# A change to a kernel

A Trainium2 kernel in raw Bass. Each change is traced through the code before it is run; then its result is given, and at the end why.

## The inputs

From the reference program:

~~~python
D_MODEL = 1024
BATCH = 1
SEQ = 256
DEPTH = 1
HEAD_DIM = 64
N_HEADS_MOBA = 8
N_HEADS_SB = 8
MOBA_WIDTH = N_HEADS_MOBA * HEAD_DIM
SB_WIDTH = N_HEADS_SB * HEAD_DIM
N_BRANCHES = 2
IN_WIDTH = 3 * MOBA_WIDTH + 3 * SB_WIDTH + N_BRANCHES * D_MODEL
MOBA_BLOCK = 256
MOBA_TOPK = 3
MOBA_Q_CHUNK = 16
SB_Q_BLOCK = 128
D_FF = 2816
CONV_WIDTH = 3
REL_BUCKETS = 32
REL_MAX_DIST = 128
NORM_EPS = 1e-6
NEG_INF = -1e30
DEPTH_2 = 2
GRID_W = 64
CTX_LEN = 256
EPS = 1e-6
A_WIDTH = D_MODEL // 2
A_CONV_W = 31
B_GROUPS = 4
B_WIDTH = D_MODEL // 2
B_GROUP_DIM = B_WIDTH // B_GROUPS
C_WIDTH = D_MODEL // 2
C_CONV_W = 3
N_Q_HEADS = (D_MODEL // 2) // HEAD_DIM
N_KV_HEADS = max(N_Q_HEADS // 4, 1)
Q_GROUP = N_Q_HEADS // N_KV_HEADS
ATT_WIDTH = N_Q_HEADS * HEAD_DIM
KV_WIDTH = N_KV_HEADS * HEAD_DIM
WINDOW = 128
BLOCK = 128
ROPE_BASE = 10000.0
NEG_INF_2 = -1e30
EVEN_IN = 3 * A_WIDTH + 2 * B_WIDTH
EVEN_MIX = A_WIDTH + B_WIDTH
ODD_MIX = C_WIDTH + ATT_WIDTH
def setup_inputs(seed=0):
    out = dict(first_inputs(seed))
    for name, value in second_inputs(seed + 1).items():
        if name != "x":
            out[name + "_2"] = value
    return out
def setup_inputs(seed=0):
    import zlib
    import numpy as np
    out = dict(_drawn_inputs(seed))
    spreads = {}
    factors = {'b_conv': 4.628,
     'ctx_2': 16.248,
     'c_ctx_2': 7.575,
     'e_norm_2': 8.0,
     'e_b_mod_2': 5.238,
     'e_a_conv_b_2': 8.0,
     'e_a_ln_g_2': 8.0,
     'e_a_ln_b_2': 8.0,
     'e_a_pw_b_2': 8.0,
     'o_norm_2': 7.673,
     'o_b_mod_2': 3.637,
     'o_sink_2': 8.0,
     'final_norm_2': 8.43}
    for name, (base, spread) in spreads.items():
        noise = np.random.default_rng([zlib.crc32(name.encode()), seed]).standard_normal(out[name].shape)
        drawn = base * np.exp(spread * noise) if base else spread * noise
        out[name] = __import__('jax').numpy.asarray(drawn.astype(out[name].dtype))
    for name, factor in factors.items():
        out[name] = (out[name] * factor).astype(out[name].dtype)
    return out
~~~

## The kernel

This version passes the check below. Parts that the changes do not touch are left out, as marked.

~~~python
import numpy as np
from contextlib import ExitStack
import concourse.bass as bass
from concourse import mybir
F32 = mybir.dt.float32
F32R = mybir.dt.float32r
BF16 = mybir.dt.bfloat16
ALU = mybir.AluOpType
ACT = mybir.ActivationFunctionType
AX_X = mybir.AxisListType.X
P = 128
T = 256
D = 1024
# ... lines 14 to 16 left out
FF_STEPS = 11
# ... lines 18 to 24 left out
LIN_QKV, LIN_GATE, LIN_BR, LIN_OUT, LIN_FFN = 0, 12, 20, 24, 28
LIN_EIN = LIN_FFN + 3 * FF_STEPS
LIN_PW = LIN_EIN + 10
LIN_EOUT = LIN_PW + 1
LIN_OIN = LIN_EOUT + 4
LIN_OOUT = LIN_OIN + 13
N_LIN = LIN_OOUT + 4
W_PAIRS = 8
MOD_FIRST = 8
N_MOD = 48
LIN_OPEN = 1
# ... lines 36 to 46 stand in the diff
    return LIN_FFN + (4 + 3 * c if c < FF_STEPS - 3 else 22 + c)
def stream_order():
    order = [("lin", 0)] + [("mod", m) for m in range(MOD_FIRST)]
    m = MOD_FIRST
    for j in range(LIN_BR + 3):
        order += [("lin", j)] if j else []
        n = int(j % 3 == 2) if j < LIN_GATE else 0 if j == LIN_GATE else 2 if j < LIN_BR - 1 else 1
        order += [("mod", m + k) for k in range(n)]
# ... lines 55 to 65 stand in the diff
    assert m == N_MOD
    return order
ORDER = stream_order()
RAW_OF_LIN = [0] * N_LIN
RAW_OF_MOD = [0] * N_MOD
for _r, (_kind, _n) in enumerate(ORDER):
    (RAW_OF_LIN if _kind == "lin" else RAW_OF_MOD)[_n] = _r
VEC_SIZES = [("mod_bias", 4 * N_MOD), ("g_mix", 8), ("g_ffn", 8), ("g_final", 8),
             ("e_norm", 8), ("o_norm", 8), ("final_norm", 8), ("w_conv", 132), ("b_conv", 44),
             ("a_conv_w", 124), ("a_conv_b", 4), ("ln_g", 4), ("ln_b", 4), ("pw_b", 4),
             ("o_conv", 12), ("sink", 8)]
VEC = {}
_at = 0
for _n, _s in VEC_SIZES:
    VEC[_n] = _at
    _at += _s
N_VEC = _at
C0 = {"ident": 0, "ones": 128}
# ... lines 84 to 89 left out
def build(nc, xs_d, cond_d, vec_d, rel_d, w_d, fw_d, c0_d, c1_d, c2_d, c3_d, diff_d, out_d):
    ctx = ExitStack()
    with ctx:
# ... lines 93 to 95 left out
        def sem(name):
            if name not in sems:
                sems[name] = ctx.enter_context(nc.semaphore(name))
            return sems[name]
# ... lines 100 to 107 left out
        vec = sb("vec", [P, N_VEC])
# ... lines 109 to 117 left out
        arena = sb("arena", [P, 10496])
        att = sb("att", [P, 7 * 384])
        rstd = sb("rstd", [P, 2 * T])
        bank = [ctx.enter_context(nc.psum_tensor(f"bank{i}", [P, 512], F32)) for i in range(4)]
        wide = ctx.enter_context(nc.psum_tensor("wide", [P, 4, 512], F32))
# ... lines 123 to 127 left out
        norm_tmp = att[:, 0:2048].rearrange("p (k n) -> p k n", n=T)
        gain_sq = arena[:, 4096:6144].rearrange("p (k n) -> p k n", n=T)
        rstd2 = arena[:, 6144:6400]
# ... lines 131 to 135 left out
        prob, sb_t, sb_r, sb_e = (att[:, 384 * i:384 * (i + 1)] for i in range(4))
        pt = [att[:, 384 * 4:384 * 5], att[:, 384 * 5:384 * 6]]
        aw = att[:, 384 * 6:384 * 7]
        mix = arena[:, 0:2048]
        mix2 = arena[:, 2048:3072]
        cv = arena[:, 3072:3584].rearrange("p (t n) -> p t n", n=T)
        cg = arena[:, 3584:4096].rearrange("p (t n) -> p t n", n=T)
        gain_rows = arena[:, 6400:7424].rearrange("p (k n) -> p k n", n=P)
        last_x = gain_sq
        def ffn_g(c):
            if c == FF_STEPS - 2:
                return h_hi[:, 0:2, T:2 * T], h_lo[:, 0:2, T:2 * T]
            return g_hi[:, :, :], g_lo[:, :, :]
        cos_l = consts[:, 0:512].rearrange("p (l n) -> p l n", n=T)
        sin_l = consts[:, 512:1024].rearrange("p (l n) -> p l n", n=T)
# ... lines 151 to 158 stand in the diff
        ln_tmp = arena[:, 0:2048].rearrange("p (t n) -> p t n", n=512)
# ... lines 160 to 166 stand in the diff
        k_raw = arena[:, 2560:2816]
        v_tok = arena[:, 3072:3584].rearrange("p (t n) -> p t n", n=P)
        rot_tmp = arena[:, 3584:4608]
        ccx = arena[:, 4608:4608 + 4 * 258].rearrange("p (t n) -> p t n", n=258)
        cb = arena[:, 5696:6720].rearrange("p (t n) -> p t n", n=T)
        cg_ag = arena[:, 6720:8768].rearrange("p (t n) -> p t n", n=T)
        y_c = arena[:, 0:1024].rearrange("p (t n) -> p t n", n=T)
        c3 = arena[:, 9472:9472 + N_C3]
        rope_cos, rope_sin, swap, band = c3[:, 0:256], c3[:, 256:512], c3[:, 512:640], c3[:, 640:896]
        w_prob = [[att[:, 1024 * n + 512 * b:1024 * n + 512 * (b + 1)] for b in range(2)] for n in range(2)]
        w_pt = [[consts[:, 1024 * n + 512 * b:1024 * n + 512 * (b + 1)] for b in range(2)] for n in range(2)]
        ident16, band16 = mask16[:, 0:P], mask16[:, P:3 * P]
        def col(name, i):
            return vec[:, bass.ds(VEC[name] + i, 1)]
        def modc(m, t, v=0):
# ... lines 182 to 193 stand in the diff
            return modv[:, 4 * base:4 * base + 16].rearrange("p (k v) -> p k v", v=2)[:, :, v]
        class Steps:
            def __init__(self, eng, name):
                self.eng, self.sem, self.base = eng, sem(name), 0
            def mark(self, ins):
                self.base += 1
                ins.then_inc(self.sem, 1)
# ... lines 201 to 216 left out
        def _(sp):
            def load(r, slot, freed=None):
                if freed is not None:
                    sp.wait_ge(sem("lo_done" if freed[0] == "lin" else "mod_done"), freed[1] + 1)
                src = w_d[bass.ds(r, 1), :, :].rearrange("a p n -> (a p) n")
                sp.dma_start(raw[:, slot, :], src).then_inc(sem(f"arrived{slot}"), 16)
# ... lines 223 to 235 left out
        def _(pool):
            pool.memset(zeros[:, :], 0.0).then_inc(sem("zeros_set"), 1)
            for h in range(NH):
                pool.wait_ge(sem("sb_ln"), h + 1)
                pool.wait_ge(sem("sb_relu"), h + 1)
                nc.gpsimd.tensor_tensor(sb_r, sb_r, sb_t, ALU.add).then_inc(sem("sb_sum"), 1)
                pool.wait_ge(sem("sb_sum"), h + 1)
                nc.gpsimd.tensor_tensor(sb_r, sb_r, past, ALU.mult).then_inc(sem("sb_kept"), 1)
            def product(c):
                pool.wait_ge(sem("gelu_done"), c + 1)
                pool.wait_ge(sem("value_conv"), c + 1)
                nc.gpsimd.tensor_tensor(cv, cv, cg, ALU.mult).then_inc(sem("ffn_mult"), 1)
                pool.wait_ge(sem("g_hi_done"), c + 1)
                hi, lo = ffn_g(c)
                nc.gpsimd.tensor_tensor(lo, cv, hi.bitcast(F32), ALU.subtract).then_inc(sem("g_lo_done"), 1)
# ... lines 251 to 270 stand in the diff
                nc.gpsimd.tensor_tensor(y_b[:, g, :], y_b[:, g, :], sgate[:, 4 + g, :], ALU.mult).then_inc(sem("y_b"), 1)
        @block.scalar
        def _(act):
            me = Steps(act, "act_steps")
# ... lines 275 to 279 left out
            act.dma_start(vec[:, :], vec_d).then_inc(sem("vec_loaded"), 16)
            def split(j, slot=None, rslot=None, arrived=None):
# ... lines 282 to 288 left out
                    act.wait_ge(sem("lin_done"), LIN_OPEN + j - (SPL - 1))
                nc.scalar.copy(w_hi[:, slot, :], raw[:, rslot, :]).then_inc(sem("hi_done"), 1)
# ... lines 291 to 301 left out
            def rstd_of(name):
# ... lines 303 to 307 left out
                nc.scalar.activation(out, out, ACT.Exp, scale=-0.5).then_inc(sem("rstd_ready"), 1)
            def shift_hi(name):
                n, s, _, (sh, v), before = NORMS[name]
                for k in range(KT):
                    act.wait_ge(sem("normed"), before + k + 1)
                    nc.scalar.activation(h_hi[:, k, s * T:(s + 1) * T], norm_tmp[:, k, :], ACT.Identity,
                                         bias=shift_col(sh, k, v), scale=1.0).then_inc(sem("norm_hi"), 1)
            eps_col = small[:, 63:64]
            eps2_col = small[:, 59:60]
            EPS_AP = eps_col
# ... lines 318 to 321 left out
            nc.scalar.copy(urow, bank[3][0:8, 0:384]).then_inc(sem("bias_row_out"), 1)
# ... lines 323 to 344 left out
                    act.wait_ge(sem("lin_done"), LIN_OPEN + j + 1)
# ... lines 346 to 394 left out
                    act.wait_ge(sem("lin_done"), LIN_OPEN + j + 1)
                    nc.scalar.copy(gate[:, 512 * h:512 * (h + 1)], bank[j % 2][:, :]).then_inc(sem("gate_evac"), 1)
            act.wait_ge(sem("pv_done"), NH)
            nc.scalar.copy(h_hi[:, 3::4, T:2 * T], wide[:, 3, :].rearrange("p (a n) -> p a n", a=2)).then_inc(sem("att_hi"), 1)
# ... lines 399 to 427 left out
            def conv_first(which, dst, c, src=None):
                for t in range(2):
                    tile = 2 * c + t + (22 if which else 0)
                    nc.scalar.activation(dst[:, t, :], (src or bank[which])[:, t * T:(t + 1) * T], ACT.Identity,
                                         bias=col("b_conv", tile), scale=col("w_conv", 88 + tile)).then_inc(sem("tap2"), 1)
# ... lines 433 to 435 left out
                act.wait_ge(sem("lin_done"), LIN_OPEN + j + 1)
# ... lines 437 to 442 left out
                act.wait_ge(sem("lin_done"), LIN_OPEN + j + 1)
                conv_first(1, cg, c)
            def product_hi(c):
# ... lines 446 to 448 left out
                if 0 < c < FF_STEPS - 2:
                    act.wait_ge(sem("lin_done"), LIN_OPEN + ffn_down(c - 1) + 1)
                elif c == FF_STEPS - 1:
                    act.wait_ge(sem("lin_done"), LIN_OPEN + ffn_down(c - 2) + 1)
                nc.scalar.copy(ffn_g(c)[0], cv).then_inc(sem("g_hi_done"), 1)
            act.wait_ge(sem("gain_col"), 2)
            for k in range(KT):
                nc.scalar.activation(gain_rows[:, k, :], c0[:, C0["ones"]:C0["ones"] + P], ACT.Copy,
                                     scale=gain_col[:, k:k + 1]).then_inc(sem("gain_rows"), 1)
# ... lines 458 to 470 left out
            me.mark(nc.scalar.activation(rstd2, bank[3][:, 0:T], ACT.Ln, bias=eps2_col, scale=1.0 / D))
            me.wait()
            nc.scalar.activation(rstd2, rstd2, ACT.Exp, scale=-0.5).then_inc(sem("rstd_ready"), 1)
            shift_hi("even_x")
            act.wait_ge(sem("final_sum"), 1)
            me.mark(nc.scalar.activation(rstd[:, 0:T], bank[2][:, 0:T], ACT.Ln, bias=EPS_AP, scale=1.0 / D))
            me.wait()
            nc.scalar.activation(rstd[:, 0:T], rstd[:, 0:T], ACT.Exp, scale=-0.5).then_inc(sem("final_rstd"), 1)
            shift_hi("even_ctx")
            act.wait_ge(sem("fold_done"), 1)
            nc.scalar.copy(fold[:, :, 0, :], bank[0][:, :].rearrange("p (g n) -> p g n", g=4)).then_inc(sem("fold_ready"), 1)
            nc.scalar.copy(fold[:, :, 1, :], bank[1][:, :].rearrange("p (g n) -> p g n", g=4)).then_inc(sem("fold_ready"), 1)
# ... lines 483 to 485 left out
            def fourier_evac(g):
                for s in range(2):
                    act.wait_ge(sem("four_a"), 2 * g + s + 1)
                    if g:
                        act.wait_ge(sem("four_b"), g)
                    nc.scalar.copy(four[s], bank[2 * s][:, :]).then_inc(sem("four_ready"), 1)
# ... lines 492 to 523 stand in the diff
                else:
# ... lines 525 to 544 stand in the diff
                    act.wait_ge(sem("ln_scaled"), t + 1)
                    me.mark(nc.scalar.activation(conv[:, t, :], conv[:, t, :], ACT.Silu, bias=col("ln_b", t),
                                                 scale=col("ln_g", t)))
                    silu_at.append(me.value())
# ... lines 549 to 557 stand in the diff
                act.wait_ge(sem("y_b"), t + 1)
                nc.scalar.copy(h_hi[:, t, :], y_b[:, t, :]).then_inc(sem("y_hi"), 1)
            act.wait_ge(sem("u_lo"), 4)
            act.dma_start(c3, c3_d).then_inc(sem("c3_loaded"), 16)
            load_ln_exp()
# ... lines 563 to 565 left out
            for i in range(4):
                split(LIN_EOUT + i + 2)
# ... lines 568 to 572 left out
            split(LIN_OIN + 2)
# ... lines 574 to 577 left out
            for i in range(3):
                j = LIN_OIN + i
                if i:
                    split(j + 2)
                act.wait_ge(sem("lin_done"), LIN_OPEN + j + 1)
                if i < 2:
                    nc.scalar.copy(q_raw[:, 512 * i:512 * (i + 1)], wide[:, i, :]).then_inc(sem("q_raw"), 1)
                else:
                    nc.scalar.copy(k_raw, wide[:, 2, 0:T]).then_inc(sem("q_raw"), 1)
                    nc.scalar.copy(k_all[:, T:2 * T], wide[:, 2, T:2 * T]).then_inc(sem("kv_evac"), 1)
                    nc.scalar.copy(v_tok, wide[:, 3, :].rearrange("p (t n) -> p t n", n=P)).then_inc(sem("kv_evac"), 1)
            act.wait_ge(sem("c0_loaded"), 16)
            nc.scalar.copy(ident16, c0[:, C0["ident"]:C0["ident"] + P]).then_inc(sem("mask16_set"), 1)
            act.wait_ge(sem("c3_loaded"), 16)
            nc.scalar.copy(band16, band).then_inc(sem("mask16_set"), 1)
            def window_pt(p):
                for b in range(2):
# ... lines 595 to 597 left out
                    nc.scalar.copy(w_pt[p % 2][b], bank[2 + b][:, :]).then_inc(sem("wpt_ready"), 1)
            def oin_evac(c):
                act.wait_ge(sem("lin_done"), LIN_OPEN + LIN_OIN + 3 + c + 1)
                src = wide[:, c % 2, :].rearrange("p (t n) -> p t n", n=T)
                if c < 4:
                    ins = nc.scalar.copy(ccx[:, c:c + 2, 1:1 + T], src)
                elif c < 6:
                    ins = nc.scalar.copy(cb[:, 2 * c - 8:2 * c - 6, :], src)
                elif c < 8:
                    ins = nc.scalar.copy(cg_ag[:, 2 * (c - 6):2 * (c - 6) + 2, :], src)
                else:
                    ins = nc.scalar.activation(cg_ag[:, 2 * (c - 6):2 * (c - 6) + 2, :], src, ACT.Silu)
                ins.then_inc(sem("oin_evac"), 1)
# ... lines 611 to 632 left out
            nc.scalar.copy(h_hi[:, 0:4, T:2 * T], y_c).then_inc(sem("yo_hi"), 1)
# ... lines 634 to 643 left out
            for k in range(KT):
                act.wait_ge(sem("oout_evac"), k + 1)
                square("last", k)
                nc.scalar.activation(last_x[:, k, :], xs[:, k, 0:T], ACT.Copy,
                                     scale=col("final_norm", k)).then_inc(sem("last_scaled"), 1)
            rstd_of("last")
        @block.vector
        def _(dve):
            me = Steps(dve, "dve_steps")
            def mod(m, rslot, arrived, j, slot, both=None):
                if both is None:
                    both = E_SC <= m < O_GT
# ... lines 656 to 660 left out
                    dve.wait_ge(sem("lin_done"), LIN_OPEN + j - (SPL - 1))
# ... lines 662 to 699 left out
            def mod_bias(m0, m1):
# ... lines 701 to 703 left out
                dst, bias = modv[:, a:b], vec[:, VEC["mod_bias"] + a:VEC["mod_bias"] + b]
                if one:
                    dst, bias = (z.rearrange("p (c v) -> p c v", v=2)[:, :, 0] for z in (dst, bias))
# ... lines 707 to 747 left out
            for h in range(NH + 1):
# ... lines 749 to 776 left out
                nc.vector.tensor_scalar(prob[:, 128:384], prob[:, 128:384], small[:, 7:8], None,
                                        ALU.mult).then_inc(sem("prob_ready"), 1)
                split(j + 2, done=1)
            dve.wait_ge(sem("att_hi"), 4)
            nc.vector.tensor_tensor(h_lo[:, 3::4, T:2 * T], wide[:, 3, :].rearrange("p (a n) -> p a n", a=2),
                                    h_hi[:, 3::4, T:2 * T].bitcast(F32), ALU.subtract).then_inc(sem("att_lo"), 1)
            mod_bias(8, 20)
            coefficients(8, "g_ffn", mod_row(ADA_SC_F, 0))
            for i in range(4):
                split(LIN_BR + i + 2)
                n, two = i // 2, i % 2
                dve.wait_ge(sem("lin_done"), LIN_OPEN + LIN_BR + i + 1)
                if i == 0:
                    dve.wait_ge(sem("gates_ready"), 1)
                src = wide[:, 2 * two:2 * two + 2, :].rearrange("p b n -> p (b n)")
                g = gate[:, 2048 * two + 1024 * n:2048 * two + 1024 * (n + 1)]
                m = mix[:, 1024 * n:1024 * (n + 1)]
                if not two:
                    nc.vector.tensor_tensor(m, src, g, ALU.mult).then_inc(sem("br_evac"), 1)
                else:
                    if n:
                        dve.wait_ge(sem("mixed"), n)
                    nc.vector.tensor_tensor(mix2, src, g, ALU.mult).then_inc(sem("br_evac"), 1)
                    dve.wait_ge(sem("br_evac"), i + 1)
                    nc.vector.tensor_tensor(m, m, mix2, ALU.add).then_inc(sem("mixed"), 1)
                    dve.wait_ge(sem("mixed_hi"), n + 1)
                    nc.vector.tensor_tensor(h_lo[:, 4 * n:4 * n + 4, 0:T], m.rearrange("p (k n) -> p k n", n=T),
                                            h_hi[:, 4 * n:4 * n + 4, 0:T].bitcast(F32),
                                            ALU.subtract).then_inc(sem("mixed_lo"), 1)
            for i in range(4):
                split(LIN_OUT + i + 2)
                if i < 3:
                    dve.wait_ge(sem("lin_done"), LIN_OPEN + LIN_OUT + i + 1)
                for t in range(2):
# ... lines 811 to 814 left out
                        dve.wait_ge(sem("lin_done"), LIN_OPEN + LIN_OUT + 4)
                    src = halves(bank[i % 2])[t] if k < 7 else bank[0][:, 0:T]
                    nc.vector.scalar_tensor_tensor(xs[:, k, 0:T], src, shift_col(ADA_GT_M, k),
                                                   xs[:, k, 0:T], ALU.mult, ALU.add).then_inc(sem("out_evac"), 1)
            norm("ffn", 2)
            def conv_taps(which, dst, c, src=None):
                src = src or bank[which]
# ... lines 822 to 827 left out
                for t in range(2):
                    tile = 2 * c + t + (22 if which else 0)
                    ins = nc.vector.scalar_tensor_tensor(dst[:, t, 2:T], src[:, t * T:(t + 1) * T - 2],
# ... lines 831 to 833 left out
                ins.then_inc(sem("gate_conv" if which else "value_conv"), 1)
            nc.vector.tensor_tensor(gain_col, vec[:, VEC["g_final"]:VEC["g_final"] + 8], vec[:, VEC["g_final"]:VEC["g_final"] + 8],
                                    ALU.mult).then_inc(sem("gain_col"), 1)
            dve.wait_ge(sem("gain_col"), 1)
            nc.vector.tensor_scalar(gain_col, gain_col, EPS, None, ALU.add).then_inc(sem("gain_col"), 1)
            for c in range(FF_STEPS):
                split(ffn_up(c) + 2)
                conv_taps(0, cv, c, bank[2] if c == 0 else None)
                split(ffn_up(c) + 3)
                conv_taps(1, cg, c)
                if 0 < c < FF_STEPS - 2 or c == FF_STEPS - 1:
                    split(ffn_down(c - 1 if c < FF_STEPS - 2 else c - 2) + 2)
            split(ffn_down(FF_STEPS - 2) + 2)
# ... lines 847 to 850 left out
            split(ffn_down(FF_STEPS - 1) + 2)
            dve.wait_ge(sem("coef_ready"), 3)
            nc.vector.tensor_tensor(coef[:, 16:24], coef[:, 16:24], vec[:, VEC["g_final"]:VEC["g_final"] + 8],
                                    ALU.mult).then_inc(sem("coef_ready"), 1)
            for k in range(KT):
                if k % 2 == 0:
                    if k < 6:
                        dve.wait_ge(sem("down_bank"), k // 2 + 1)
                    else:
                        dve.wait_ge(sem("lin_done"), LIN_OPEN + LIN_EIN)
                nc.vector.scalar_tensor_tensor(xs[:, k, 0:T], wide[:, k // 2, (k % 2) * T:(k % 2 + 1) * T],
                                               shift_col(ADA_GT_F, k), xs[:, k, 0:T], ALU.mult,
# ... lines 863 to 869 stand in the diff
                    dve.wait_ge(sem("final_rstd"), 1)
                    for k in range(KT):
                        nc.vector.scalar_tensor_tensor(xs[:, k, 0:T], xs[:, k, 0:T], col("g_final", k), rstd[:, 0:T],
# ... lines 873 to 896 stand in the diff
                if t < 4:
                    nc.vector.tensor_tensor(conv[:, t, :], conv[:, t, :], rstd[:, :], ALU.mult).then_inc(sem("ln_scaled"), 1)
                if t >= 2:
                    dve.wait_ge(sem("u_hi"), t - 1)
                    nc.vector.tensor_tensor(h_lo[:, t - 2, :], conv[:, t - 2, :], h_hi[:, t - 2, :].bitcast(F32),
                                            ALU.subtract).then_inc(sem("u_lo"), 1)
            for t in range(4):
                if t < 3:
# ... lines 905 to 912 stand in the diff
            for t in range(4):
                dve.wait_ge(sem("y_hi"), 5 + t)
                nc.vector.tensor_tensor(h_lo[:, t, :], y_b[:, t, :], h_hi[:, t, :].bitcast(F32),
                                        ALU.subtract).then_inc(sem("y_lo"), 1)
            split(LIN_PW + 2)
            def eout_evac(i, t, s):
                c, k = eout_k(i, t, s)
                nc.vector.scalar_tensor_tensor(xs[:, k, c], wide[:, 2 * (i % 2) + t, c], shift_col(E_GT, k, s),
                                               xs[:, k, c], ALU.mult, ALU.add).then_inc(sem("eout_evac"), 1)
            dve.wait_ge(sem("final_scaled"), KT)
            for i in range(4):
                split(LIN_EOUT + i + 2)
                if i < 3:
                    dve.wait_ge(sem("lin_done"), LIN_OPEN + LIN_EOUT + i + 1)
# ... lines 927 to 937 left out
            dve.wait_ge(sem("lin_done"), LIN_OPEN + LIN_EOUT + 4)
# ... lines 939 to 956 left out
            nc.vector.tensor_tensor(q_rot.rearrange("p t n -> p (t n)"), q_raw, rot_tmp, ALU.add).then_inc(sem("roped"), 1)
# ... lines 958 to 961 left out
            nc.vector.tensor_tensor(k_all[:, 0:T], k_raw, rot_tmp[:, 0:T], ALU.add).then_inc(sem("roped"), 1)
# ... lines 963 to 965 left out
            for p in range(W_PAIRS):
# ... lines 967 to 976 left out
                nc.vector.tensor_tensor(small[:, 38:40], nb, sinks[:, t, :], ALU.add).then_inc(sem("wneg_max"), 1)
                split(LIN_OIN + 4 + p + 2)
                if p in (0, 2):
                    c = p + 1
                    dve.wait_ge(sem("lin_done"), LIN_OPEN + LIN_OIN + 3 + c + 1)
                    dve.wait_ge(sem("oin_evac"), c // 2 + 1)
                    dst = ccx[:, c - 1:c + 1, 1:1 + T]
                    nc.vector.tensor_tensor(dst, dst, wide[:, 1, :].rearrange("p (t n) -> p t n", n=T),
                                            ALU.mult).then_inc(sem("ccx_done"), 1)
# ... lines 986 to 991 left out
                for b in range(2):
                    nc.vector.tensor_scalar(w_prob[p % 2][b], w_prob[p % 2][b], inv[:, b:b + 1], None,
                                            ALU.mult).then_inc(sem("wprob_ready"), 1)
# ... lines 995 to 1028 left out
            for i in range(4):
                if i < 3:
                    dve.wait_ge(sem("lin_done"), LIN_OPEN + LIN_OOUT + i + 1)
                for t in range(2):
# ... lines 1033 to 1036 left out
                        dve.wait_ge(sem("lin_done"), LIN_OPEN + LIN_OOUT + 4)
                    src = halves(bank[i % 2])[t] if k < 7 else bank[0][:, 0:T]
# ... lines 1039 to 1047 left out
        def _(pe):
            mm = nc.tensor.matmul
            ident, ones = c0[:, 0:P], c0[:, P:2 * P]
# ... lines 1051 to 1066 left out
                last.then_inc(sem("lin_done"), 1)
# ... lines 1068 to 1072 left out
                last.then_inc(sem("lin_done"), 1)
# ... lines 1074 to 1079 left out
                        last.then_inc(sem("lin_done"), LIN_OPEN)
# ... lines 1081 to 1091 left out
                                last.then_inc(sem("lin_done"), 1)
                for k in range(KT):
                    last = triple(second[1], whl((j + 1) % SPL, 256 * k + P, P), hhl(k, 0, T), k == 0, k == KT - 1)
                last.then_inc(sem("lin_done"), 1)
# ... lines 1096 to 1185 left out
                last.then_inc(sem("lin_done"), 1)
# ... lines 1187 to 1198 left out
                        last.then_inc(sem("lin_done"), 1)
# ... lines 1200 to 1212 left out
                    last.then_inc(sem("lin_done" if m else "out_half"), 1)
# ... lines 1214 to 1228 left out
                last.then_inc(sem("lin_done"), 1)
# ... lines 1230 to 1245 left out
            pe.wait_ge(sem("g_lo_done"), FF_STEPS)
# ... lines 1247 to 1262 left out
            mm(bank[1][:, :], dft_d[:, P:2 * P], fw, start=True, stop=True).then_inc(sem("fold_done"), 1)
            def fourier_a(g):
                if g:
                    pe.wait_ge(sem("four_ready"), 2 * g)
                else:
                    pe.wait_ge(sem("fold_ready"), 2)
                    pe.wait_ge(sem("ein_evac"), 6)
                for s in range(2):
                    for lt in range(2):
                        last = mm(bank[2 * s][:, lt * T:(lt + 1) * T], b_val[:, g, s * T + lt * P:s * T + (lt + 1) * P],
                                  fold[:, g, :, :].rearrange("p c n -> p (c n)"), start=True, stop=True)
                    last.then_inc(sem("four_a"), 1)
            def fourier_b(g):
                pe.wait_ge(sem("four_ready"), 2 * g + 2)
                if g:
                    pe.wait_ge(sem("y_b_raw"), g)
                for s in range(2):
                    for q, (part, table) in enumerate(((0, cos_l), (1, sin_l))):
                        for lt in range(2):
                            last = mm(bank[1][:, s * T:(s + 1) * T], four[s][:, lt * T + part * P:lt * T + (part + 1) * P],
                                      table[:, lt, :], start=(q == 0 and lt == 0), stop=(q == 1 and lt == 1))
                last.then_inc(sem("four_b"), 1)
            def ein_part(i, k, s):
                for m in range(2):
                    last = triple(wide[:, 2 * (i % 2) + m, s * T:(s + 1) * T], whl((LIN_EIN + i) % SPL, 256 * k + P * m, P),
                                  hhl(k, s * T, T), k == 0, k == KT - 1)
                return last
            pe.wait_ge(sem("lo_done"), LIN_EIN + 2)
# ... lines 1291 to 1298 left out
                    last = ein_part(i, k, 1)
                last.then_inc(sem("lin_done"), 1)
            for i in range(2, 10):
                j = LIN_EIN + i
# ... lines 1303 to 1325 stand in the diff
                for k in range(4):
                    if m == 0:
                        pe.wait_ge(sem("u_lo"), k + 1)
                    last = triple(wide[:, m, :], whl(LIN_PW % SPL, 512 * k + P * m, P), hhl(k, 0, 2 * T), k == 0, k == 3)
                last.then_inc(sem("pw_tile" if m < 3 else "lin_done"), 1)
            order = [(k, (k + 4) % KT) for k in range(KT)]
            for i in range(3):
                j = LIN_EOUT + i
# ... lines 1334 to 1338 left out
            j = LIN_EOUT + 3
            pe.wait_ge(sem("lo_done"), j + 1)
            pe.wait_ge(sem("eout_evac"), 8)
            for s in range(2):
                for m in range(2):
                    if s:
                        pe.wait_ge(sem("eout_evac"), 13 + m)
                    for n, (k, hk) in enumerate(order):
# ... lines 1347 to 1369 left out
            last.then_inc(sem("lin_done"), 1)
# ... lines 1371 to 1375 left out
            mm(bank[2][:, 0:T], swap, k_raw, start=True, stop=True).then_inc(sem("rot_done"), 1)
# ... lines 1377 to 1390 left out
                    last.then_inc(sem("lin_done"), 1)
# ... lines 1392 to 1458 left out
                last.then_inc(sem("lin_done"), 1)
# ... lines 1460 to 1469 left out
                last.then_inc(sem("lin_done" if m else "oout_half"), 1)
                sum_squares("last", range(6) if m == 0 else (6, 7))
def shape_constants():
# ... lines 1473 to 1493 left out
    scale = 1.0 / np.sqrt(T * P)
# ... lines 1495 to 1528 left out
def kernel(**inputs):
# ... lines 1530 to 1574 left out
    bias = [ba[D:2 * D], ba[:D], ba[2 * D:3 * D], ba[3 * D:4 * D], ba[4 * D:5 * D], ba[5 * D:]]
    for b in (a["e_b_mod_2"][0], a["o_b_mod_2"][0]):
        bias += [b[D:2 * D], b[:D], b[2 * D:]]
    bias = np.repeat(tiles(np.concatenate(bias)), 2, axis=1)
    sink = np.broadcast_to(a["o_sink_2"][0][None, :], (P, 8))
    vec = np.concatenate([bias, tiles(a["g_mix"][0]), tiles(a["g_ffn"][0]), tiles(a["g_final"]),
# ... lines 1581 to 1597 left out
~~~

## The check

Each version is built for the chip and then run in the instruction-level simulator with its race detector on. The run must end, and the outputs must be finite and agree with the reference within bounds. A version can fail by a data race, a semaphore race, a deadlock, NaN or inf, wrong values, a read of memory that it has not written, or a refusal by the build. The simulator fills memory that was never written with NaN and refuses most reads of bytes that still belong to an earlier tile.

## Change 1, to the kernel above

~~~diff
--- before.py
+++ after.py
@@ -36,11 +36,10 @@
 ADA_SC_M, ADA_SH_M, ADA_GT_M, ADA_SH_F, ADA_SC_F, ADA_GT_F = 0, 4, 8, 12, 16, 20
 E_SC, E_SH, E_GT, O_SC, O_SH, O_GT = 24, 28, 32, 36, 40, 44
 CONV_W = 31
-CONV_VECTOR = {2: [(0, 0, 13)], 3: [(0, 13, 25)], 4: [(0, 25, 31), (2, 0, 4)], 5: [(2, 4, 16)], 6: [(2, 16, 28)],
-               7: [(2, 28, 31), (3, 0, 14)], 8: [(3, 14, 31)]}
-CONV_SCALAR = {2: [(1, 0, 7)], 3: [(1, 7, 14)], 4: [(1, 14, 21)], 5: [(1, 21, 28)], 6: [(1, 28, 31), (3, 0, 6)],
-               7: [(3, 6, 17)], 8: [(3, 17, 28)], 9: [(3, 28, 31)]}
-PRODS = 3
+HALF_TAPS = 16
+CONV_STEPS = {2: [("both", 0, 0, 12)], 3: [("both", 0, 12, 16), ("parts", 0, 0, 8)], 4: [("parts", 0, 8, 16), ("parts", 1, 0, 4)],
+              5: [("parts", 1, 4, 16)], 6: [("both", 2, 0, 13)], 7: [("both", 2, 13, 16), ("parts", 2, 0, 9)],
+              8: [("parts", 2, 9, 16), ("parts", 3, 0, 5)], 9: [("parts", 3, 5, 16)]}
 def ffn_up(c):
     return LIN_FFN + (0 if c == 0 else 3 * c - 1 if c < FF_STEPS - 1 else 28)
 def ffn_down(c):
@@ -55,11 +54,11 @@
         m += n
     order += [("lin", j) for j in range(LIN_BR + 3, LIN_FFN + 1)]
     for j in range(LIN_FFN + 1, LIN_EIN):
-        n = int(j == LIN_FFN + 1 or j in [ffn_down(c) for c in range(FF_STEPS - 3)] or j in (ffn_up(10) + 1, ffn_down(10)))
+        n = int(j in [ffn_down(c) for c in range(1, FF_STEPS - 3)] + [ffn_up(c) for c in (4, 7, 10)] + [ffn_up(0) + 1, ffn_up(10) + 1])
         order += [("mod", m + k) for k in range(n)] + [("lin", j)]
         m += n
     for j in range(LIN_EIN, N_LIN):
-        n = int(LIN_EIN + 2 <= j < LIN_EIN + 4 or LIN_EOUT < j < LIN_EOUT + 4 or LIN_OIN + 4 <= j < LIN_OIN + 8)
+        n = int(LIN_EOUT < j <= LIN_EOUT + 4 or LIN_OIN + 4 <= j < LIN_OIN + 8)
         order += [("mod", m + k) for k in range(n)]
         m += n
         order += [("lin", j)]
@@ -151,8 +150,9 @@
         dft_d = att[:, 2048:2304]
         fw = consts[:, 1024:1536]
         fold = consts[:, 1024:2048].rearrange("p (g c n) -> p g c n", g=4, c=2)
-        UW = T + 30
-        u_pad = arena[:, 0:4 * 2 * UW].rearrange("p (t s n) -> p t s n", t=4, s=2)
+        UW = T // 2 + 15
+        u_pad = arena[:, 0:4 * 4 * UW].rearrange("p (t s b n) -> p t s b n", t=4, s=2, b=2)
+        UDATA = (8, 7)
         b_val = arena[:, 2304:4352].rearrange("p (t n) -> p t n", n=512)
         sgate = arena[:, 4352:8448].rearrange("p (t n) -> p t n", n=512)
         conv = arena[:, 8448:10496].rearrange("p (t n) -> p t n", n=512)
@@ -160,7 +160,9 @@
         glu = arena[:, 4352:5376].rearrange("p (t n) -> p t n", n=512)
         y_b = b_val
         four = [att[:, 0:512], att[:, 512:1024]]
-        conv_prod = [att[:, 1024 + 512 * n:1536 + 512 * n] for n in range(PRODS)]
+        diffs = [att[:, 1024 + 2 * UW * n:1024 + 2 * UW * (n + 1)].rearrange("p (s n) -> p s n", s=2) for n in range(2)]
+        tap_sum = att[:, 2304:2364]
+        both_taps = [att[:, 1600 + T * n:1600 + T * (n + 1)].rearrange("p (s n) -> p s n", s=2) for n in range(2)]
         q_raw = arena[:, 0:1024]
         q_rot = arena[:, 1024:2048].rearrange("p (t n) -> p t n", n=T)
         k_all = arena[:, 2048:2560]
@@ -182,12 +184,12 @@
             return modv[:, mod_col(m, t, v):mod_col(m, t, v) + 1]
         def shift_col(base, k, v=0):
             return modc(base + k // 2, k % 2, v)
-        def conv_part(t, k, engine):
-            acc, src = conv[:, t, :].rearrange("p (s n) -> p s n", s=2), u_pad[:, t, :, k:k + T]
-            if t == 3:
-                s = 0 if engine == "vector" else 1
-                acc, src = acc[:, s, :], src[:, s, :]
-            return acc, src
+        def u_rows(t, parity, m, n=T // 2):
+            return u_pad[:, t, :, parity, m:m + n]
+        def conv_half(t, parity):
+            return conv[:, t, T * parity:T * (parity + 1)].rearrange("p (s n) -> p s n", s=2)
+        def by_parity(tile, parity):
+            return tile.rearrange("p (s n b) -> p b s n", s=2, b=2)[:, parity]
         def halves(b):
             return b[:, 0:T], b[:, T:2 * T]
         def mod_row(base, v):
@@ -251,20 +253,10 @@
             for c in range(FF_STEPS):
                 product(c)
             pool.wait_ge(sem("ffn_down_evac"), 8)
-            pool.memset(u_pad[:, :, :, 0:15], 0.0).then_inc(sem("pads_set"), 1)
-            pool.memset(u_pad[:, :, :, 15 + T:UW], 0.0).then_inc(sem("pads_set"), 1)
-            n = 0
-            for t in (1, 3):
-                pool.wait_ge(sem("conv_opened"), 1 if t == 1 else 2)
-                for k in range(1, CONV_W):
-                    acc, _ = conv_part(t, k, "scalar")
-                    pool.wait_ge(sem("prod_ready"), n + 1)
-                    if n:
-                        pool.wait_ge(sem("prod_used"), n)
-                    prod = conv_prod[n % PRODS]
-                    prod = prod.rearrange("p (s n) -> p s n", s=2) if t == 1 else prod[:, 0:T]
-                    nc.gpsimd.tensor_tensor(acc, acc, prod, ALU.add).then_inc(sem("prod_used"), 1)
-                    n += 1
+            for parity in range(2):
+                first = UDATA[parity]
+                pool.memset(u_pad[:, :, :, parity, 0:first], 0.0).then_inc(sem("pads_set"), 1)
+                pool.memset(u_pad[:, :, :, parity, first + T // 2:UW], 0.0).then_inc(sem("pads_set"), 1)
             for g in range(4):
                 pool.wait_ge(sem("y_b_raw"), g + 1)
                 pool.wait_ge(sem("ein_evac"), 10)
@@ -492,32 +484,18 @@
             def fourier_out(g):
                 act.wait_ge(sem("four_b"), g + 1)
                 nc.scalar.copy(y_b[:, g, :], bank[1][:, :]).then_inc(sem("y_b_raw"), 1)
-            n_prod = 0
             for i in range(10):
                 split(LIN_EIN + i + 2)
-                for t, k0, k1 in CONV_SCALAR.get(i, ()):
-                    act.wait_ge(sem("glu_done"), 1 if t == 1 else 2)
-                    act.wait_ge(sem("pads_set"), 2)
-                    for k in range(k0, k1):
-                        acc, src = conv_part(t, k, "scalar")
-                        if k == 0:
-                            nc.scalar.activation(acc, src, ACT.Identity, bias=col("a_conv_b", t),
-                                                 scale=col("a_conv_w", t)).then_inc(sem("conv_opened"), 1)
-                            continue
-                        if n_prod >= PRODS:
-                            act.wait_ge(sem("prod_used"), n_prod - PRODS + 1)
-                        prod = conv_prod[n_prod % PRODS]
-                        prod = prod.rearrange("p (s n) -> p s n", s=2) if t == 1 else prod[:, 0:T]
-                        nc.scalar.activation(prod, src, ACT.Copy,
-                                             scale=col("a_conv_w", 4 * k + t)).then_inc(sem("prod_ready"), 1)
-                        n_prod += 1
                 act.wait_ge(sem("lin_done"), LIN_OPEN + LIN_EIN + i + 1)
                 src = chunk_banks(i)
                 if i < 4 and i % 2 == 0:
-                    ins = nc.scalar.copy(u_pad[:, i:i + 2, :, 15:15 + T], src.rearrange("p t (s n) -> p t s n", s=2))
+                    for parity in (1, 0):
+                        first = UDATA[parity]
+                        ins = nc.scalar.copy(u_pad[:, i:i + 2, :, parity, first:first + T // 2].rearrange("p t s n -> p (t s) n"),
+                                             src.rearrange("p t (s n b) -> p b (t s) n", s=2, b=2)[:, 1 - parity])
                 elif i < 4:
                     if i == 3:
-                        act.wait_ge(sem("glu_done"), 1)
+                        act.wait_ge(sem("glu_done"), 2)
                     ins = nc.scalar.activation(glu, src, ACT.Sigmoid)
                 elif i < 6:
                     ins = nc.scalar.copy(b_val[:, 2 * (i - 4):2 * (i - 4) + 2, :], src)
@@ -525,20 +503,21 @@
                     t = 2 * (i - 6)
                     ins = nc.scalar.activation(sgate[:, t:t + 2, :], src, ACT.Silu)
                 ins.then_inc(sem("ein_evac"), 1)
-                if i >= 7:
-                    fourier_out(i - 7)
-                if i >= 6:
-                    fourier_evac(i - 6)
-            fourier_out(3)
             load_ln_exp()
+            for g in range(2):
+                fourier_evac(g)
+                fourier_out(g)
+            fourier_evac(2)
             for t in range(4):
                 act.wait_ge(sem("centered"), t + 1)
                 nc.scalar.activation(ln_tmp[:, t, :], conv[:, t, :], ACT.Square).then_inc(sem("ln_squares"), 1)
+            fourier_out(2)
             act.wait_ge(sem("ln_sumsq"), 1)
-            me.mark(nc.scalar.activation(rstd[:, :], bank[3][:, :], ACT.Ln, bias=EPS_AP, scale=1.0 / 512))
+            me.mark(nc.scalar.activation(rstd[:, :], wide[:, 3, :], ACT.Ln, bias=EPS_AP, scale=1.0 / 512))
             me.wait()
             nc.scalar.activation(rstd[:, :], rstd[:, :], ACT.Exp, scale=-0.5).then_inc(sem("ln_rstd"), 1)
             preload(ACT.Silu)
+            fourier_evac(3)
             silu_at = []
             for t in range(5):
                 if t < 4:
@@ -549,9 +528,10 @@
                 if t:
                     act.wait_ge(me.sem, silu_at[t - 1])
                     nc.scalar.copy(h_hi[:, t - 1, :], conv[:, t - 1, :]).then_inc(sem("u_hi"), 1)
+            fourier_out(3)
             split(LIN_PW + 2)
             for t in range(4):
-                act.wait_ge(sem("y_a"), t + 1)
+                act.wait_ge(sem("y_a"), 2 * t + 2)
                 nc.scalar.copy(h_hi[:, 4 + t, :], ln_tmp[:, t, :]).then_inc(sem("y_hi"), 1)
             act.wait_ge(sem("lin_done"), LIN_OPEN + LIN_PW + 1)
             for t in range(4):
@@ -863,7 +843,43 @@
                                                ALU.add).then_inc(sem("ffn_down_evac"), 1)
             norm("even_x", 5, rstd_of=rstd2)
             norm("even_ctx", 5)
+            tap_cols = vec[:, VEC["a_conv_w"]:VEC["a_conv_w"] + 120].rearrange("p (j b t) -> p b j t", b=2, t=4)
+            nc.vector.tensor_tensor(tap_sum.rearrange("p (j t) -> p j t", t=4), tap_cols[:, 0], tap_cols[:, 1],
+                                    ALU.add).then_inc(sem("tap_sum"), 1)
             taps = 0
+            def tap(out, src, weight, acc, before=1):
+                nonlocal taps
+                dve.wait_ge(sem("conv_tap"), taps - before + 1)
+                nc.vector.scalar_tensor_tensor(out, src, weight, acc, ALU.mult, ALU.add).then_inc(sem("conv_tap"), 1)
+                taps += 1
+            def taps_of_both(t0, j0, j1):
+                nonlocal taps
+                for j in range(j0, j1):
+                    for n in range(2):
+                        t, m1 = t0 + n, both_taps[n]
+                        weight = tap_sum[:, 4 * j + t:4 * j + t + 1] if j < 15 else col("a_conv_w", 8 * j + t)
+                        if j == 0:
+                            nc.vector.tensor_scalar(m1, u_rows(t, 1, 0), weight, col("a_conv_b", t), ALU.mult,
+                                                    ALU.add).then_inc(sem("conv_tap"), 1)
+                            taps += 1
+                        else:
+                            tap(m1, u_rows(t, 1, j), weight, m1, 2)
+            def taps_of_parts(t, j0, j1):
+                nonlocal taps
+                m1 = both_taps[t % 2]
+                if j0 == 0:
+                    for n in range(2):
+                        dve.wait_ge(sem("conv_tap"), taps)
+                        nc.vector.tensor_tensor(diffs[n][:, :, 0:UW - n], u_rows(t, 0, n, UW - n), u_rows(t, 1, 0, UW - n),
+                                                ALU.subtract).then_inc(sem("conv_diff"), 1)
+                    dve.wait_ge(sem("conv_diff"), 2 * t + 2)
+                for j in range(j0, j1):
+                    for n in range(2):
+                        if n and j == 15:
+                            continue
+                        acc = conv_half(t, n)
+                        tap(acc, diffs[n][:, :, j:j + T // 2], col("a_conv_w", 8 * j + 4 * n + t), acc if j else m1,
+                            2 if 0 < j < 15 else 1)
             for i in range(10):
                 split(LIN_EIN + i + 2)
                 if i == 0:
@@ -873,24 +889,22 @@
                                                        ALU.mult, ALU.mult).then_inc(sem("final_scaled"), 1)
                 if i in (2, 4):
                     dve.wait_ge(sem("ein_evac"), i)
-                    dst = u_pad[:, i - 2:i, :, 15:15 + T]
-                    nc.vector.tensor_tensor(dst, dst, glu.rearrange("p t (s n) -> p t s n", s=2),
-                                            ALU.mult).then_inc(sem("glu_done"), 1)
-                for t, k0, k1 in CONV_VECTOR.get(i, ()):
-                    dve.wait_ge(sem("glu_done"), 1 if t == 0 else 2)
-                    dve.wait_ge(sem("pads_set"), 2)
-                    for k in range(k0, k1):
-                        acc, src = conv_part(t, k, "vector")
-                        if k == 0:
-                            ins = nc.vector.tensor_scalar(acc, src, col("a_conv_w", t), col("a_conv_b", t), ALU.mult, ALU.add)
-                        else:
-                            dve.wait_ge(sem("conv_tap"), taps)
-                            ins = nc.vector.scalar_tensor_tensor(acc, src, col("a_conv_w", 4 * k + t), acc, ALU.mult, ALU.add)
-                        ins.then_inc(sem("conv_tap"), 1)
-                        taps += 1
+                    for parity in range(2):
+                        first = UDATA[parity]
+                        dst = u_pad[:, i - 2:i, :, parity, first:first + T // 2].rearrange("p t s n -> p (t s) n")
+                        gate_half = glu.rearrange("p t (s n b) -> p b (t s) n", s=2, b=2)[:, 1 - parity]
+                        nc.vector.tensor_tensor(dst, dst, gate_half, ALU.mult).then_inc(sem("glu_done"), 1)
+                for kind, t, j0, j1 in CONV_STEPS.get(i, ()):
+                    dve.wait_ge(sem("glu_done"), 2 if t < 2 else 4)
+                    dve.wait_ge(sem("pads_set"), 4)
+                    dve.wait_ge(sem("tap_sum"), 1)
+                    if kind == "both":
+                        taps_of_both(t, j0, j1)
+                    else:
+                        taps_of_parts(t, j0, j1)
             dve.wait_ge(sem("ln_sum"), 1)
             for t in range(4):
-                nc.vector.scalar_tensor_tensor(conv[:, t, :], bank[2][:, :], -1.0 / 512, conv[:, t, :],
+                nc.vector.scalar_tensor_tensor(conv[:, t, :], bank[3][:, :], -1.0 / 512, conv[:, t, :],
                                                ALU.mult, ALU.add).then_inc(sem("centered"), 1)
             dve.wait_ge(sem("ln_rstd"), 1)
             for t in range(6):
@@ -905,8 +919,10 @@
                     dve.wait_ge(sem("pw_tile"), t + 1)
                 else:
                     dve.wait_ge(sem("lin_done"), LIN_OPEN + LIN_PW + 1)
-                nc.vector.scalar_tensor_tensor(ln_tmp[:, t, :], wide[:, t, :], col("pw_b", t), sgate[:, t, :],
-                                               ALU.add, ALU.mult).then_inc(sem("y_a"), 1)
+                for parity in range(2):
+                    pw = wide[:, t, T * parity:T * (parity + 1)].rearrange("p (s n) -> p s n", s=2)
+                    nc.vector.scalar_tensor_tensor(by_parity(ln_tmp[:, t, :], parity), pw, col("pw_b", t),
+                                                   by_parity(sgate[:, t, :], parity), ALU.add, ALU.mult).then_inc(sem("y_a"), 1)
                 dve.wait_ge(sem("y_hi"), t + 1)
                 nc.vector.tensor_tensor(h_lo[:, 4 + t, :], ln_tmp[:, t, :], h_hi[:, 4 + t, :].bitcast(F32),
                                         ALU.subtract).then_inc(sem("y_lo"), 1)
@@ -1303,23 +1319,28 @@
                 b = 2 * (i % 2)
                 pe.wait_ge(sem("ein_evac"), i - 1)
                 features(j, j % SPL, (wide[:, b, :], wide[:, b + 1, :]), 0, 2 * T)
-                if i >= 7:
-                    fourier_b(i - 7)
-                if i >= 6:
-                    fourier_a(i - 6)
-            fourier_b(3)
-            pe.wait_ge(sem("four_ready"), 8)
-            for n, t in enumerate((0, 2, 1, 3)):
-                if t != 1:
-                    pe.wait_ge(sem("conv_tap"), CONV_W * {0: 1, 2: 2, 3: 3}[t])
-                if t in (1, 3):
-                    pe.wait_ge(sem("prod_used"), (CONV_W - 1) * (1 if t == 1 else 2))
-                last = mm(bank[2][:, :], ones, conv[:, t, :], start=(n == 0), stop=(n == 3))
-            last.then_inc(sem("ln_sum"), 1)
+            def ln_sum(t):
+                pe.wait_ge(sem("conv_tap"), 32 * (t // 2 + 1) + 31 * (t + 1))
+                last = mm(bank[3][:, :], ones, conv[:, t, :], start=(t == 0), stop=(t == 3))
+                if t == 3:
+                    last.then_inc(sem("ln_sum"), 1)
+            fourier_a(0)
+            fourier_b(0)
+            ln_sum(0)
+            ln_sum(1)
+            fourier_a(1)
+            fourier_b(1)
+            ln_sum(2)
+            ln_sum(3)
+            fourier_a(2)
+            fourier_b(2)
+            pe.wait_ge(sem("ein_evac"), 10)
             for t in range(4):
                 pe.wait_ge(sem("ln_squares"), t + 1)
-                last = mm(bank[3][:, :], ones, ln_tmp[:, t, :], start=(t == 0), stop=(t == 3))
+                last = mm(wide[:, 3, :], ones, ln_tmp[:, t, :], start=(t == 0), stop=(t == 3))
             last.then_inc(sem("ln_sumsq"), 1)
+            fourier_a(3)
+            fourier_b(3)
             pe.wait_ge(sem("lo_done"), LIN_PW + 1)
             pe.wait_ge(sem("ein_evac"), 10)
             for m in range(4):
~~~

### Trace

1. Hunks in order.
 - Tables: `CONV_VECTOR`, `CONV_SCALAR` and `PRODS` give way to `CONV_STEPS`.
 - `stream_order`: mod chunks move between the FFN, EIN and EOUT ranges.
 - Views: `u_pad` is split by parity (`UW` = 143, arena). `diffs`, `both_taps` and `tap_sum` replace `conv_prod` in `att`.
 - Helpers: `u_rows`, `conv_half` and `by_parity` replace `conv_part`.
 - Pool: four pad memsets; the product additions go.
 - Scalar: convolution products go, `u_pad` is written by parity, the glu wait at i=3 becomes 2, and the Fourier evacuations move after the loop. The LN variance is read from `wide[:, 3]`, and `y_a` counts 2 per tile.
 - Vector: all taps, `tap_sum`, GLU by parity, centering from `bank[3]`, `y_a` by parity.
 - Tensor: Fourier and LN sums interleaved; the sum goes to `bank[3]`, the squares to `wide[:, 3]`.

2. Stream count. The new FFN mods sit at offsets 7,10,...,25 (seven), 11, 20, 28, 1 and 29, all distinct: 12. The old count was 1+8+2 = 11. The later range gives 4+4 = 8 against 2+3+4 = 9. Both total 20, so `assert m == N_MOD` holds. Mod 43 now precedes LIN_OIN's chunk, which vector splits at EOUT i=2. Most of the body of `mod` is left out.

3. Is the parity arithmetic right? Padded index p = pos+15. Even p = 2m holds odd positions, with pos 1 at m=8; odd p holds even positions, with pos 0 at m=7. `UDATA = (8, 7)` and `[:, 1 - parity]` agree. Pads cover 0:8 and 136:143, then 0:7 and 135:143, so every element is written. With E and O the two rows, even outputs are Σ w2j(E−O)[n+j] + Σ(w2j+w2j+1)O[n+j]. Odd outputs use E[n+j+1]−O[n+j] with w2j+1. `diffs[1]` is 142 wide and j=14 reads 14:142; `diffs[0]` at j=15 reads 15:143. The j=15 weight is column 120+t, and the missing 31st odd tap is skipped. The algebra holds.

4. Does column order survive? `conv` is now ordered (parity, s, n). The LN, Silu and pointwise projection act per column, and `by_parity` restores natural order in `ln_tmp` with `sgate` viewed the same way. Shapes are [P,2,128] throughout, with one PSUM input per vector instruction.

5. Space. `u_pad` is 16·143 = 2288 columns, below `b_val` at 2304. `diffs` is 1024:1596, `both_taps` 1600:2112, `tap_sum` 2304:2364. `both_taps[1]` covers 2048:2112 of `dft_d`. Can a tap overwrite it before the fold matmul? Scalar waits `fold_done` before its first `ein_evac`, and vector waits `ein_evac` ≥ 2 before the taps, so that overlap is ordered. The `norm_tmp` readers on scalar precede the same increment.

6. Tap hazards on vector. For j=1, n=0 in "both", taps=2 and before=2, giving a wait of 1: the first write to `both_taps[0]`. In "parts", j=0 waits for all taps, j=1, n=0 waits through the first accumulator write, and j=15 waits for everything. `conv_diff` is waited to 2t+2. Counts are 32 per pair and 31 per tile, so the `ln_sum` waits are 63, 94, 157 and 188, matching the execution order of `CONV_STEPS`.

7. Can the new Fourier order deadlock? g=0: `four_a` 2, `four_ready` 2, `four_b` 1, `y_b_raw` 1. g=1: tensor needs `four_ready` 4 and `y_b_raw` 1, both supplied before scalar blocks in `fourier_evac(2)`. Tensor passes the LN sums once vector's taps finish, then supplies g=2. The squares follow, then `fourier_a(3)`; scalar evacuates g=3 after `ln_rstd`, and tensor's `four_ready` 8 is met before the pointwise projection. No cycle appears.

8. PSUM. `bank[3]` was last read by the `rstd2` Ln, on scalar before `ein_evac`, hence before tap 63. `wide[:, 3]` gets the squares after `ein_evac` 10. The pointwise projection's tile m=3 follows `u_lo`, which follows `ln_rstd`. These are closed.

9. What did the removed scalar block also order? `glu = arena[:, 4352:5376]` and `sgate = arena[:, 4352:8448]` start at the same column. Vector at i=4 reads `glu` in `nc.vector.tensor_tensor(dst, dst, gate_half, ALU.mult)`, raising `glu_done` to 3 and 4. Scalar at i=6, with t=0, writes `sgate[:, 0:2, :]`, exactly columns 4352:5376. Before the change, `CONV_SCALAR[6]` included (3, 0, 6), so scalar ran `act.wait_ge(sem("glu_done"), 1 if t == 1 else 2)` with 2 just ahead of that Silu. That wait is gone. The remaining one, at i=3, is `glu_done` ≥ 2, which covers only the i=2 pair.

10. Does another path order them? Scalar at i=6 waits `lin_done` for LIN_EIN+6. Tensor's printed wait there is `ein_evac` ≥ 5, raised only by scalar. Weights for LIN_EIN+6 are split by vector at its i=4, in `split(LIN_EIN + i + 2)`, which stands before the two GLU multiplies. So that completion proves vector reached the split, not the multiplies after it. The split of LIN_EIN+7, at vector's i=5, would prove it, but tensor needs that only for i=7.

11. Scalar's own `split(LIN_EIN + 8)` at i=6 waits `lin_done` for tile LIN_EIN+5 (SPL of 3 fits the two-ahead splitting), earlier still. The raw-slot path frees through `lo_done` of a previous occupant; it would help only if that occupant were LIN_EIN+7, that is, a single raw slot, while `arrived{slot}` points to several. The slot count and the insides of `features` are left out. `pads_set` and `final_scaled` give no later edge. The Trainium skill's architecture page says engines run in parallel and are ordered only by semaphores.

12. Would timing hide it? Vector's multiplies follow the split directly, while tensor must run the whole LIN_EIN+6 chunk, so values would probably be right. The accesses still have no ordering edge: a write-after-read between scalar and vector on 4352:5376.

13. Remaining: two scalar copies per i=0,2 share one increment on the last; the skill calls the queue strict FIFO. The `y_a` waits 2t+2 match two increments.

14. Weighing. Algebra, counts, space and progress all close. The one open place is the `sgate` write at i=6 over `glu`, whose only printed wait was deleted with the convolution products. The forecast is a reported data race there; a pass would need an edge in the omitted lines or a detector that looks only at actual overlap.

Verdict before the run: it fails with a data race (chance of passing: 30 in 100).

### Result

The version failed with a data race.

~~~text
RaceCondition: Single-core race (core 0)
WRITE(arena) without proper synchronization with prior op READ(arena) which is DVE instruction #492, but this WRITE is only synchronized with DVE instructions through #491.
Prior Instruction I-2597 : DVE TensorTensor wait:S[ein_evac]>=4 out=[dt.float32@arena_set+1152:[[10496, 128], [286, 4], [1, 128]]] in=[dt.float32@arena_set+1152:[[10496, 128], [286, 4], [1, 128]], dt.float32@arena_set+4353:[[10496, 128], [2, 512]]] op=AluOpType.mult  update:S[glu_done]++1
Current Instruction I-1243 : ACT Activation wait:S[lin_done]>=69 out=[dt.float32@arena_set+4352:[[10496, 128], [1, 1024]]] in=[dt.float32@wide_set:[[2048, 128], [1, 1024]], 0, 1, 0] func=ActivationFunctionType.Silu  update:S[ein_evac]++1
~~~

## Trying a fix

Step 9 found it: the WRITE is the ACT Silu at i=6 (lin_done>=69) on columns 4352:5376; DVE #492 is the parity-0 GLU multiply at i=4, reading from 4353. The next, parity-1 multiply lacks the edge too, so the Silu needs glu_done >= 4.

~~~diff
--- before.py
+++ after.py
@@ -502,4 +502,6 @@
                 else:
                     t = 2 * (i - 6)
+                    if i == 6:
+                        act.wait_ge(sem("glu_done"), 4)
                     ins = nc.scalar.activation(sgate[:, t:t + 2, :], src, ACT.Silu)
                 ins.then_inc(sem("ein_evac"), 1)
~~~

Count 4 is the total of glu_done, so both multiplies at i=4 have finished reading glu before the Silu overwrites it. Those multiplies need ein_evac >= 4 and earlier splits, all supplied before scalar reaches i=6, so no cycle appears. Later chunks write columns from 5376, clear of glu. The remaining risk is a second fault that the first hid, likeliest in the moved mod chunks or the late Fourier order. Chance of passing: 80 in 100.

The patched version passed the check.

The run confirms that the wait closes the reported race and that no second fault in the check lay behind it; the patched version was not run on a chip. It cures the fault. Only the Silu of i=6 and what follows it on Scalar are held, so the overlap given up is the faulty one, and no part of the change is lost.

## Why change 1 failed

A write over a buffer's last readers on another engine must be ordered after them through semaphores, by a count that those readers raise or by one raised by something ordered after them. The Trainium skill's architecture page gives the rule: engines are ordered only through semaphores.

Before the change, the convolution block ahead of this Silu waited for the two GLU multiplies of that version, one at i=2 and one at i=4.

On a chip the hazard is real, but Tensor's whole LIN_EIN+6 chunk probably gives Vector time; harm there is not run.

The trace in hindsight. The trace's forecast was right. Steps 9 and 10 decided it and hold: the shared start column, the deleted wait, and a weight split that "proves vector reached the split, not the multiplies after it".

Recounted: 12 + 8 = 20 mods, 16·143 = 2288, tap waits 63, 94, 157, 188.

Step 11 rested on left-out lines, for SPL and the raw slots; the failing run settles that no hidden edge ordered the pair. Step 12's probable right values remain not run.

To carry over. When a block of work leaves an engine, list every wait it contained and check that each later access those waits ordered, on that engine or on one that it signals, is still ordered; a chain through an earlier instruction of the other engine does not cover the reads issued after it.
